# A change to a kernel

A Trainium2 kernel in Tile. Each change is traced through the code before it is run; then its result is given, and at the end why.

## The inputs

From the reference program:

~~~python
D_MODEL = 1024
BATCH = 1
SEQ = 1024
DEPTH = 1
CHUNK = 64
CONV_WIDTH = D_MODEL
CONV_GROUPS = 16
CONV_K = 3
LRU_WIDTH = D_MODEL
LRU_HEADS = 16
LRU_HEAD_DIM = LRU_WIDTH // LRU_HEADS
LRU_CONV_K = 4
LRU_C = 8.0
D_FF = ((-(-8 * D_MODEL // 3)) + 255) // 256 * 256
RMS_EPS = 1e-6
IN_WIDTHS = (CONV_WIDTH, CONV_WIDTH, CONV_WIDTH, LRU_WIDTH, LRU_WIDTH, D_MODEL, D_MODEL)
IN_TOTAL = sum(IN_WIDTHS)
SPLIT_POINTS = tuple(int(v) for v in np.cumsum(IN_WIDTHS)[:-1])
kernel_name = "hybrid_shortconv_rglru_gated_merge"
_drawn_inputs = setup_inputs
def setup_inputs(seed: int = 0) -> dict:
    key = jax.random.key(seed)
    ks = jax.random.split(key, 24)
    f32 = jnp.float32
    nrm = lambda k, shape, fan_in: jax.random.normal(k, shape, f32) * (fan_in ** -0.5)
    x = jax.random.normal(ks[0], (BATCH, SEQ, D_MODEL), f32)
    ln1_g = 1.0 + 0.02 * jax.random.normal(ks[1], (DEPTH, D_MODEL), f32)
    w_in = nrm(ks[2], (DEPTH, D_MODEL, IN_TOTAL), D_MODEL)
    conv_a_w = nrm(ks[3], (DEPTH, CONV_K, CONV_WIDTH), CONV_K)
    conv_b_w = nrm(ks[4], (DEPTH, LRU_CONV_K, LRU_WIDTH), LRU_CONV_K)
    conv_b_b = 0.02 * jax.random.normal(ks[5], (DEPTH, LRU_WIDTH), f32)
    lru_wa = nrm(ks[6], (DEPTH, LRU_HEADS, LRU_HEAD_DIM, LRU_HEAD_DIM), LRU_HEAD_DIM)
    lru_ba = 0.02 * jax.random.normal(ks[7], (DEPTH, LRU_WIDTH), f32)
    lru_wx = nrm(ks[8], (DEPTH, LRU_HEADS, LRU_HEAD_DIM, LRU_HEAD_DIM), LRU_HEAD_DIM)
    lru_bx = 0.02 * jax.random.normal(ks[9], (DEPTH, LRU_WIDTH), f32)
    u = jax.random.uniform(ks[10], (DEPTH, LRU_WIDTH), f32, 0.9, 0.999)
    s = u ** (1.0 / LRU_C)
    lru_lambda = jnp.log(s) - jnp.log1p(-s)
    w_out_a = nrm(ks[11], (DEPTH, CONV_WIDTH, D_MODEL), CONV_WIDTH)
    w_out_b = nrm(ks[12], (DEPTH, LRU_WIDTH, D_MODEL), LRU_WIDTH)
    gate_bias = 0.02 * jax.random.normal(ks[13], (DEPTH, 2, D_MODEL), f32)
    w_o = nrm(ks[14], (DEPTH, D_MODEL, D_MODEL), D_MODEL)
    ln2_g = 1.0 + 0.02 * jax.random.normal(ks[15], (DEPTH, D_MODEL), f32)
    w_ffn_gate = nrm(ks[16], (DEPTH, D_MODEL, D_FF), D_MODEL)
    w_ffn_up = nrm(ks[17], (DEPTH, D_MODEL, D_FF), D_MODEL)
    w_ffn_down = nrm(ks[18], (DEPTH, D_FF, D_MODEL), D_FF)
    final_g = 1.0 + 0.02 * jax.random.normal(ks[19], (D_MODEL,), f32)
    return {"x": x, "ln1_g": ln1_g, "w_in": w_in, "conv_a_w": conv_a_w,
            "conv_b_w": conv_b_w, "conv_b_b": conv_b_b, "lru_wa": lru_wa,
            "lru_ba": lru_ba, "lru_wx": lru_wx, "lru_bx": lru_bx,
            "lru_lambda": lru_lambda, "w_out_a": w_out_a, "w_out_b": w_out_b,
            "gate_bias": gate_bias, "w_o": w_o, "ln2_g": ln2_g,
            "w_ffn_gate": w_ffn_gate, "w_ffn_up": w_ffn_up,
            "w_ffn_down": w_ffn_down, "final_g": final_g}
def setup_inputs(seed=0):
    import zlib
    import numpy as np
    out = dict(_drawn_inputs(seed))
    spreads = {}
    factors = {'ln1_g': 2.743,
     'lru_ba': 59.662,
     'lru_bx': 54.703,
     'gate_bias': 8.0,
     'ln2_g': 12.072,
     'final_g': 8.047,
     'conv_b_b': 4.791}
    for name, (base, spread) in spreads.items():
        noise = np.random.default_rng([zlib.crc32(name.encode()), seed]).standard_normal(out[name].shape)
        drawn = base * np.exp(spread * noise) if base else spread * noise
        out[name] = __import__('jax').numpy.asarray(drawn.astype(out[name].dtype))
    for name, factor in factors.items():
        out[name] = (out[name] * factor).astype(out[name].dtype)
    return out
~~~

## The kernel

This version passes the check below.

~~~python
from collections import deque
from contextlib import ExitStack
import concourse.bass as bass
import concourse.tile as tile
from concourse import mybir
from concourse._compat import with_exitstack
F32 = mybir.dt.float32
F32R = mybir.dt.float32r
AF = mybir.ActivationFunctionType
ALU = mybir.AluOpType
P = 128
T = 1024
D = 1024
KT = D // P
HN = 512
H0, H1 = slice(0, HN), slice(HN, T)
NFF = 22
EPS = 1e-6
NF, NW, NRAW, NS, NT = 28, 6, 9, 5, 10
LEAD = 5
GROUPS = ((0, 3), (3, 3), (6, 4))
LAST = 20
PIECES = ((0, 512, (1, 4)), (512, 256, (1, 4, 6)), (768, 256, (1, 4, 6)))
FIN_AT, FIN_N = 2, 1
V_CA, V_CB, V_CBB, V_BA, V_BX, V_LAM = 0, 24, 56, 64, 72, 80
V_GA, V_GB, V_G1, V_G2, V_GF = 88, 96, 104, 112, 120
NV = 128
PRODS = {
    "P5": ("S1", "T1", "c", True),
    "P1": ("A11", "B11", "a", True),
    "P6": ("S2", "T2", "b", True),
    "P2": ("A12", "B21", "a", False),
    "P7": ("S3", "T3", "b", False),
    "P4": ("A22", "T4", "b", False),
    "P3": ("S4", "B22", "c", False),
}
FORMS = ("T1", "B11", "T2", "B21", "T3", "T4", "B22")
@with_exitstack
def trunk(ctx: ExitStack, tc: tile.TileContext, xT, w_first, w_std, w_in, w_ob, w_oa, w_o, w_gu, wd0, wd1, wd2, w_dl,
          lru, vec, out):
    nc = tc.nc
    cp = ctx.enter_context(tc.tile_pool(name="cp", bufs=1))
    sb = ctx.enter_context(tc.tile_pool(name="sb", bufs=1))
    dr = ctx.enter_context(tc.tile_pool(name="dr", bufs=1, space=bass.MemoryType.DRAM))
    pp = ctx.enter_context(tc.tile_pool(name="pp", bufs=2, space=bass.MemoryType.PSUM))
    cnt = [0]
    def nm(s):
        cnt[0] += 1
        return f"{s}{cnt[0]}"
    def form(s):
        return sb.tile([P, 2, HN], F32R, tag="f", name=nm(s), bufs=NF)
    def wide(s, dt=F32):
        return sb.tile([P, T], dt, tag="f", name=nm(s), bufs=NF)
    def wtile(s):
        return sb.tile([P, 2, HN], F32R, tag="w", name=nm(s), bufs=NW)
    def raw_t(s):
        return sb.tile([P, HN], F32, tag="raw", name=nm(s), bufs=NRAW)
    def sum_t(s, dt=F32):
        return sb.tile([P, HN], dt, tag="raw", name=nm(s), bufs=NRAW)
    pool = {"s": tc.tile_pool(name="lp", bufs=1)}
    pool["now"] = pool["s"].__enter__()
    def second_pool():
        pool["s"].__exit__(None, None, None)
        pool["now"] = ctx.enter_context(tc.tile_pool(name="vp", bufs=1))
        pool["late"] = True
    def half(s, dt=F32):
        if "late" in pool:
            return sum_t(s, dt)
        return pool["now"].tile([P, HN], dt, tag="s", name=nm(s), bufs=NS)
    def late_t(s):
        return pool["now"].tile([P, T], F32, tag="v", name=nm(s), bufs=2)
    def tt(s):
        return sb.tile([P, T], F32, tag="t", name=nm(s), bufs=NT)
    def bank(tag):
        return pp.tile([P, HN], F32, tag=tag, name=nm("ps" + tag), bufs=2)
    sc = cp.tile([P, NV], F32, name="sc")
    nc.gpsimd.dma_start(sc, vec)
    ones_r = cp.tile([P, P], F32R, name="ones_r")
    nc.vector.memset(ones_r.bitcast(F32), 1.0)
    epst = cp.tile([P, 1], F32, name="epst")
    nc.vector.memset(epst, EPS)
    def col(base, c):
        return sc[:, base + c : base + c + 1]
    def split(src, hi, lo):
        nc.scalar.activation(hi, src, AF.Copy)
        nc.vector.tensor_sub(lo, src, hi.bitcast(F32))
    def split_w(src, s, n=HN):
        w = wtile(s)
        split(src, w[:, 0, :n], w[:, 1, :n])
        return w
    def mm(o, l, r, start, stop):
        nc.tensor.matmul(o, lhsT=l, rhs=r, start=start, stop=stop, skip_group_check=True)
    def sum_split(S, banks, tile_of):
        for h, b in zip((H0, H1), banks):
            hi, lo = tile_of("shi"), tile_of("slo")
            split(S[:, h], hi, lo)
            for i, s in enumerate((lo, hi)):
                mm(b, ones_r, s, i == 0, i == 1)
    def rstd(pst, R, v, y):
        n = pst.shape[-1]
        if n > 256:
            nc.scalar.activation(y, pst, AF.Ln, scale=1.0 / D, bias=epst[:, 0:1])
            nc.scalar.activation(y, y, AF.Exp, scale=-0.5)
        else:
            nc.scalar.activation(y, pst, AF.Sqrt, scale=1.0 / D, bias=epst[:, 0:1])
        nc.vector.tensor_scalar(v, pst, 1.0 / D, EPS, op0=ALU.mult, op1=ALU.add)
        if n <= 256:
            nc.vector.reciprocal(y, y)
        nc.vector.tensor_mul(v, v, y)
        nc.vector.scalar_tensor_tensor(v, v, -0.5, y, op0=ALU.mult, op1=ALU.mult)
        nc.vector.scalar_tensor_tensor(R, v, 1.5, y, op0=ALU.add, op1=ALU.mult)
    def form_steps(y, F, qs):
        def keep(n, q, src):
            f = form(n.lower())
            split(src, f[:, 0, :], f[:, 1, :])
            F[n][q] = f
        def b11(q):
            a, b = y[2 * q], y[2 * q + 1]
            keep("B11", q, a[:, H0])
            nc.vector.tensor_sub(a[:, H0], a[:, H0], a[:, H1])
        ts = {}
        def b21(q):
            b = y[2 * q + 1]
            keep("B21", q, b[:, H0])
            nc.vector.tensor_sub(b[:, H0], b[:, H0], ts[q])
        def t2(q):
            a, b = y[2 * q], y[2 * q + 1]
            t = half("t2")
            nc.vector.tensor_add(t, b[:, H1], a[:, H0])
            keep("T2", q, t)
            ts[q] = t
        def t1(q):
            keep("T1", q, y[2 * q][:, H0])
        def t3(q):
            a, b = y[2 * q], y[2 * q + 1]
            nc.vector.tensor_sub(a[:, H1], a[:, H1], b[:, H1])
            keep("T3", q, a[:, H1])
        def t4(q):
            keep("T4", q, y[2 * q + 1][:, H0])
        def b22(q):
            keep("B22", q, y[2 * q + 1][:, H1])
        return [[lambda q=q, f=f: f(q) for q in qs] for f in (b11, t1, t2, b21, t3, t4, b22)]
    seq = []
    class Pair:
        def __init__(self, w, F, nk, ev, c11=None):
            self.w, self.F, self.nk, self.ev, self.c11 = w, F, nk, ev, c11
            self.wf = {}
            self.raw = None
            self.banks = {}
            self.before, self.after = {}, {}
    def add_stage(pairs, joined=True, late=False):
        for i, p in enumerate(pairs):
            plist.append(p)
            nk = p.nk
            if late and i == 0:
                order = [(x, 0, nk - 1) for x in ("P5", "P1", "P6")] + [(x, nk - 1, nk) for x in ("P5", "P1", "P6")]
                order += [(x, 0, nk) for x in ("P2", "P7")]
            else:
                order = [(x, 0, nk) for x in ("P5", "P1", "P6", "P2", "P7")]
            mine = [(p, x, a, b) for x, a, b in order]
            prev = add_stage.prev
            if prev is not None:
                ahead = i > 0 or joined
                for x in ("P4", "P3"):
                    if ahead:
                        seq.append(mine.pop(0))
                    seq.append((prev, x, 0, prev.nk))
            seq.extend(mine)
            add_stage.prev = p
    add_stage.prev = None
    plist = []
    def end_stages():
        seq.extend((add_stage.prev, x, 0, add_stage.prev.nk) for x in ("P4", "P3"))
    def load_w(p):
        if p.raw is not None:
            return
        p.raw = {}
        c = p.nk * P
        for n, i in (("S1", 2), ("A11", 0), ("A12", 1), ("A22", 3)):
            p.raw[n] = raw_t("raw")
            nc.sync.dma_start(p.raw[n][:, :c], p.w[:, i].rearrange("p k m -> p (k m)"))
        add_w(p, "S1", "S1", 3)
    def add_w(p, src, name, i):
        t = p.raw[src]
        nc.gpsimd.dma_start(t[:, : p.nk * P], p.w[:, i].rearrange("p k m -> p (k m)"), accum_op=ALU.add)
        p.raw[name] = t
    NEXT = {"S1": ("S2", 0), "S2": ("S4", 1), "A11": ("S3", 2)}
    def left_form(p, x):
        n = PRODS[x][0]
        if n in p.wf:
            return
        c = p.nk * P
        load_w(p)
        if n == "S1" and p is not plist[-1]:
            load_w(plist[plist.index(p) + 1])
        p.wf[n] = split_w(p.raw[n][:, :c], "w" + n.lower(), c)
        if n in NEXT:
            add_w(p, n, *NEXT[n])
    bg = deque()
    def tick(n=1):
        for _ in range(n):
            if bg:
                bg.popleft()()
    def product(p, x, k0, k1):
        wn, bn, tag, opens = PRODS[x]
        if tag not in p.banks:
            p.banks[tag] = bank(tag)
        b, w = p.banks[tag], p.wf[wn]
        for k in range(k0, k1):
            f = p.F[bn][k]
            for n, (i, j) in enumerate(((1, 0), (0, 1), (0, 0))):
                mm(b, w[:, i, k * P : (k + 1) * P], f[:, j, :],
                   opens and k == 0 and n == 0, k == p.nk - 1 and n == 2)
    def evacuate(p, x):
        b = p.banks
        if x == "P5":
            return
        if x == "P1":
            p.t = tt("ca"), tt("cb")
            nc.scalar.activation(p.t[1][:, H0], b["a"], AF.Copy)
        t0, t1 = p.t
        if x == "P6":
            nc.vector.tensor_sub(t0[:, H1], b["b"], t1[:, H0])
        if x == "P2":
            if p.c11:
                p.c11(t0[:, H0], b["a"])
            else:
                nc.scalar.activation(t0[:, H0], b["a"], AF.Copy)
        if x == "P7":
            nc.vector.tensor_sub(t1[:, H1], b["b"], t1[:, H0])
            nc.vector.tensor_sub(t1[:, H1], t1[:, H1], b["c"])
        if x == "P4":
            nc.vector.tensor_sub(t1[:, H0], b["b"], t1[:, H0])
        if x == "P3":
            nc.vector.tensor_sub(t0[:, H1], b["c"], t0[:, H1])
            p.ev(t0, t1)
    def new_forms(nk=4):
        return {n: [None] * nk for n in FORMS}
    def at_last(pair, y, F, qs):
        steps = form_steps(y, F, qs)
        order = ("P1", "P1", "P6", "P2", "P7", "P4", "P3")
        if len(qs) < len(F["B11"]):
            order = order[2:] + order[-1:] * 2
        for x, group in zip(order, steps):
            pair.after.setdefault(x, []).extend(group)
    dsa = [dr.tile([P, T], F32, name=f"dsa{c}") for c in range(KT)]
    dsb = [dr.tile([P, T], F32, name=f"dsb{c}") for c in range(KT)]
    dya = [dr.tile([P, T], F32, name=f"dya{c}") for c in range(KT)]
    dyb = [dr.tile([P, T], F32, name=f"dyb{c}") for c in range(KT)]
    dmb = [dr.tile([P, T], F32, name=f"dmb{c}") for c in range(KT)]
    dx2 = [dr.tile([P, T], F32, name=f"dx2{c}") for c in range(KT)]
    dmi = [dr.tile([P, T], F32, name=f"dmi{c}") for c in range(NFF)]
    lam = sc[:, V_LAM : V_LAM + 8]
    sp = cp.tile([P, 8], F32, name="sp")
    e1 = cp.tile([P, 8], F32, name="e1")
    e2 = cp.tile([P, 8], F32, name="e2")
    e3 = cp.tile([P, 8], F32, name="e3")
    cpos = cp.tile([P, 8], F32, name="cpos")
    cneg = cp.tile([P, 8], F32, name="cneg")
    def softplus():
        nc.scalar.activation(e1, lam, AF.Abs)
        nc.scalar.activation(e1, e1, AF.Exp, scale=-1.0)
        nc.gpsimd.tensor_scalar(e2, e1, 2.0, None, op0=ALU.add)
        nc.vector.reciprocal(e2, e2)
        nc.gpsimd.tensor_mul(e1, e1, e2)
        nc.gpsimd.tensor_mul(e2, e1, e1)
        nc.gpsimd.tensor_scalar(e3, e2, 2.0 / 17, 2.0 / 15, op0=ALU.mult, op1=ALU.add)
        for d in (13, 11, 9, 7, 5, 3, 1):
            nc.gpsimd.tensor_mul(e3, e3, e2)
            nc.gpsimd.tensor_scalar(e3, e3, 2.0 / d, None, op0=ALU.add)
        nc.gpsimd.tensor_mul(e3, e3, e1)
        nc.gpsimd.tensor_scalar(sp, lam, -1.0, 0.0, op0=ALU.mult, op1=ALU.max)
        nc.gpsimd.tensor_add(sp, sp, e3)
        nc.gpsimd.tensor_scalar(cpos, sp, 8.0, None, op0=ALU.mult)
        nc.gpsimd.tensor_scalar(cneg, sp, -8.0, None, op0=ALU.mult)
    def conv_taps(u, src, base, nk):
        for k in range(nk - 1):
            sh = nk - 1 - k
            nc.vector.scalar_tensor_tensor(
                u[:, sh:], src[:, : T - sh], base(k), u[:, sh:], op0=ALU.mult, op1=ALU.add
            )
    hs = [None] * KT
    def lru_steps(c, xb):
        st = {}
        def conv():
            u = tt("u")
            st["u"] = u
            nc.scalar.activation(u, xb, AF.Identity, scale=col(V_CB + 24, c), bias=col(V_CBB, c))
            conv_taps(u, xb, lambda k: col(V_CB + 8 * k, c), 4)
        def weights():
            r = raw_t("lraw")
            nc.sync.dma_start(r[:, : 2 * P], lru[c].rearrange("p g m -> p (g m)"))
            w = pool["now"].tile([P, 2, 2 * P], F32R, tag="lw", name=nm("lw"), bufs=1)
            split(r[:, : 2 * P], w[:, 0], w[:, 1])
            st["w"] = w[:, 0], w[:, 1]
        def gates(h):
            u = st["u"]
            if h is H0:
                weights()
            hi, lo = half("uh", F32R), half("ul", F32R)
            split(u[:, h], hi, lo)
            whi, wlo = st["w"]
            bs = bank("x"), bank("x")
            for g, b in enumerate(bs):
                gs = slice(g * P, (g + 1) * P)
                for n, (l, r) in enumerate(((wlo, hi), (whi, lo), (whi, hi))):
                    mm(b, l[:, gs], r, n == 0, n == 2)
            r, i = half("r"), half("i")
            nc.scalar.activation(r, bs[0], AF.Sigmoid, bias=col(V_BA, c))
            nc.scalar.activation(i, bs[1], AF.Sigmoid, bias=col(V_BX, c))
            st["r"], st["i"] = r, i
        def decay(h):
            r = st["r"]
            a, w = half("aa"), half("w")
            nc.scalar.activation(a, r, AF.Exp, scale=cneg[:, c : c + 1])
            nc.scalar.activation(r, r, AF.Tanh, scale=cpos[:, c : c + 1])
            nc.scalar.activation(w, a, AF.Square)
            nc.gpsimd.tensor_mul(st["i"], st["i"], st["u"][:, h])
            nc.vector.scalar_tensor_tensor(w, w, 1.0, r, op0=ALU.add, op1=ALU.mult)
            nc.scalar.activation(w, w, AF.Sqrt)
            st["a"], st["b"] = a, w
        def scan(h):
            u, a, w = st["u"], st["a"], st["b"]
            nc.vector.tensor_mul(w, w, st["i"])
            init = 0.0 if h is H0 else u[:, HN - 1 : HN]
            nc.vector.tensor_tensor_scan(u[:, h], a, w, init, op0=ALU.mult, op1=ALU.add)
            if h is H1:
                hs[c] = u
        return [conv, lambda: gates(H0), lambda: decay(H0), lambda: scan(H0),
                lambda: gates(H1), lambda: decay(H1), lambda: scan(H1)]
    def ev_xb(q):
        def f(t0, t1):
            for c, t in ((2 * q, t0), (2 * q + 1, t1)):
                bg.extend(lru_steps(c, t))
        return f
    def ev_g(q):
        def f(t0, t1):
            tick(100)
            nc.scalar.activation(t0[:, H1], t0[:, H1], AF.Gelu_apprx_tanh)
            nc.scalar.activation(t1, t1, AF.Gelu_apprx_tanh)
            for c, t in ((2 * q, t0), (2 * q + 1, t1)):
                nc.vector.tensor_mul(t, t, hs[c])
                nc.gpsimd.dma_start(dyb[c], t)
        return f
    def gate_done(c, t, base, dst):
        nc.scalar.activation(t, t, AF.Sigmoid, bias=col(base, c))
        nc.gpsimd.dma_start(dst[c], t)
    def ev_gate(q, base, dst):
        def f(t0, t1):
            nc.scalar.activation(t0[:, H1], t0[:, H1], AF.Sigmoid, bias=col(base, 2 * q))
            nc.gpsimd.dma_start(dst[2 * q], t0)
            gate_done(2 * q + 1, t1, base, dst)
        return f
    def c11_act(func, bias=None):
        def f(dst, src):
            if bias is None:
                nc.scalar.activation(dst, src, func)
            else:
                nc.scalar.activation(dst, src, func, bias=bias)
        return f
    cx = {}
    def ev_c(q):
        def f(t0, t1):
            cx[q] = t0, t1
        return f
    def ev_x(q):
        def f(t0, t1):
            for i, t in enumerate((t0, t1)):
                c, s = 2 * q + i, cx[q][i]
                nc.vector.tensor_mul(s, s, t)
                nc.scalar.activation(t, s, AF.Copy, scale=col(V_CA + 16, c))
                conv_taps(t, s, lambda k: col(V_CA + 8 * k, c), 3)
            cx[q] = t0, t1
        return f
    def ev_b(q):
        def f(t0, t1):
            for i, t in enumerate((t0, t1)):
                nc.vector.tensor_mul(t, t, cx[q][i])
                nc.gpsimd.dma_start(dya[2 * q + i], t)
        return f
    xs, wfs, h1 = [], [], []
    std = [[bank(t), bank(t)] for t in "abc"]
    sums = [bank("x"), bank("x")]
    for _ in range(10):
        nc.tensor.matmul(sums[0][:, :P], lhsT=ones_r, rhs=ones_r, start=True, stop=True)
    raws = []
    def load_first(k):
        x = tt("x")
        src = xT[k * P : (k + 1) * P, :]
        r = raw_t("raw")
        if k == 0:
            nc.sync.dma_start(x[:, H0], src[:, H0])
            nc.scalar.dma_start(r[:, : 3 * P], w_first[k])
            nc.sync.dma_start(x[:, H1], src[:, H1])
        else:
            nc.sync.dma_start(r[:, : 3 * P], w_first[k])
            nc.sync.dma_start(x, src)
        xs.append(x)
        raws.append(r)
    def std_mm(k, w, cols, banks):
        hi, lo = h1[k]
        for h, b in zip((H0, H1), banks):
            for n, (l, r) in enumerate(((1, hi), (0, lo), (0, hi))):
                r2 = r if n != 1 else lo
                mm(b, w[:, l, cols], (hi, lo, hi)[n][:, h], k == 0 and n == 0, k == KT - 1 and n == 2)
    LAG = 2
    S = wide("S")
    def first_mm(k):
        for n in range(3):
            std_mm(k, wfs[k], slice(n * P, (n + 1) * P), std[n])
    load_first(0)
    load_first(1)
    R = wide("R")
    for k in range(KT):
        if k + 2 < KT:
            load_first(k + 2)
        x = xs[k]
        wfs.append(split_w(raws[k][:, : 3 * P], "wf", 3 * P))
        hi, lo = wide("h", F32R), wide("h", F32R)
        for hh in ((H0, H1) if k == 0 else (slice(0, T),)):
            nc.scalar.activation(hi[:, hh], x[:, hh], AF.Copy, scale=col(V_G1, k))
            nc.vector.scalar_tensor_tensor(
                lo[:, hh], x[:, hh], col(V_G1, k), hi[:, hh].bitcast(F32), op0=ALU.mult, op1=ALU.subtract
            )
        h1.append((hi, lo))
        if k == 0:
            nc.scalar.activation(S, x, AF.Square)
        else:
            sq = wide("sq")
            nc.scalar.activation(sq, x, AF.Square)
            nc.vector.tensor_add(S, S, sq)
        if k == KT - 1:
            sum_split(S, sums, lambda s: wide(s, F32R)[:, :HN])
            for h, b in zip((H0, H1), sums):
                rstd(b, R[:, h], wide("v")[:, :HN], wide("y")[:, :HN])
        if k >= LAG:
            first_mm(k - LAG)
    for k in range(KT - LAG, KT):
        first_mm(k)
    F1 = new_forms()
    for k in range(KT):
        nc.vector.scalar_tensor_tensor(xs[k], xs[k], col(V_G1, k), R, op0=ALU.mult, op1=ALU.mult)
    steps = form_steps(xs, F1, range(4))
    def std_out(c, banks):
        g = wide("sg")
        for h, b in zip((H0, H1), banks):
            nc.vector.tensor_mul(g[:, h], b, R[:, h])
        gate_done(c, g, V_GA, dsa)
    last = [bank("x"), bank("x")]
    for i in range(2):
        r = raw_t("raw")
        nc.sync.dma_start(r, w_std[:, 4 * i : 4 * i + 4].rearrange("p k m -> p (k m)"))
        w = split_w(r, "ws")
        for k in range(4 * i, 4 * i + 4):
            std_mm(k, w, slice((k % 4) * P, (k % 4 + 1) * P), last)
    for c in range(3):
        std_out(c, std[c])
    std_out(3, last)
    softplus()
    pairs = []
    n_in = [0]
    def proj(ev, c11=None):
        pairs.append(Pair(w_in[n_in[0]], F1, 4, ev, c11))
        n_in[0] += 1
    for q in range(4):
        proj(ev_xb(q))
        proj(ev_c(q))
        proj(ev_x(q))
        proj(ev_b(q))
        proj(ev_g(q), c11_act(AF.Gelu_apprx_tanh))
    for q in range(2, 4):
        proj(ev_gate(q, V_GA, dsa), c11_act(AF.Sigmoid, col(V_GA, 2 * q)))
    for q in range(4):
        proj(ev_gate(q, V_GB, dsb), c11_act(AF.Sigmoid, col(V_GB, 2 * q)))
    add_stage(pairs)
    first_pair = pairs[0]
    def loads_before(pair, x, src, n0, n1, into):
        def f():
            for c in range(n0, n1):
                t = tt("y")
                nc.gpsimd.dma_start(t, src[c])
                into[c - n0] = t
        pair.before.setdefault(x, []).append(f)
    F2, y2 = new_forms(), [None] * KT
    pairs[-3].before.setdefault("P1", []).append(second_pool)
    loads_before(pairs[-2], "P7", dyb, 0, KT, y2)
    pairs[-1].before.setdefault("P1", []).append(lambda: at_last(pairs[-1], y2, F2, range(4)))
    def loaded(src, c0):
        ts = late_t("ld"), late_t("ld")
        for i, t in enumerate(ts):
            nc.gpsimd.dma_start(t, src[c0 + i])
        return ts
    def ev_ob(q):
        def f(t0, t1):
            for i, (t, s) in enumerate(zip((t0, t1), loaded(dsb, 2 * q))):
                nc.vector.tensor_mul(t, t, s)
                nc.gpsimd.dma_start(dmb[2 * q + i], t)
        return f
    pb = [Pair(w_ob[q], F2, 4, ev_ob(q)) for q in range(4)]
    add_stage(pb)
    F3, y3 = new_forms(), [None] * KT
    loads_before(pb[-2], "P7", dya, 0, KT, y3)
    pb[-1].before.setdefault("P1", []).append(lambda: at_last(pb[-1], y3, F3, range(4)))
    mg = [None] * KT
    F4 = new_forms()
    def ev_oa(q):
        def f(t0, t1):
            s = loaded(dsa, 2 * q)
            for i, t in enumerate((t0, t1)):
                nc.vector.tensor_mul(t, t, s[i])
            s = loaded(dmb, 2 * q)
            for i, t in enumerate((t0, t1)):
                nc.vector.tensor_add(t, t, s[i])
                mg[2 * q + i] = t
            if q == 3:
                for group in form_steps(mg, F4, (3,)):
                    for g in group:
                        g()
        return f
    pa_ = [Pair(w_oa[q], F3, 4, ev_oa(q)) for q in range(4)]
    add_stage(pa_)
    pa_[-1].before.setdefault("P1", []).append(lambda: at_last(pa_[-1], mg, F4, range(3)))
    F5, h2, S2 = new_forms(), [None] * KT, {}
    def ev_o(q):
        def f(t0, t1):
            xs_ = loaded([xT[m * P : (m + 1) * P, :] for m in range(KT)], 2 * q)
            for i, (t, x) in enumerate(zip((t0, t1), xs_)):
                m = 2 * q + i
                nc.vector.tensor_add(x, x, t)
                nc.scalar.activation(t, x, AF.Copy, scale=col(V_G2, m))
                h2[m] = t
                nc.gpsimd.dma_start(dx2[m], x)
                if m == 0:
                    S2[0] = pool["now"].tile([P, T], F32, name="S2")
                for h in (H0, H1):
                    if m == 0:
                        nc.scalar.activation(S2[0][:, h], x[:, h], AF.Square)
                    else:
                        sq = sum_t("sq")
                        nc.scalar.activation(sq, x[:, h], AF.Square)
                        nc.vector.tensor_add(S2[0][:, h], S2[0][:, h], sq)
            if q == 3:
                for group in form_steps(h2, F5, (3,)):
                    for g in group:
                        g()
        return f
    po = [Pair(w_o[q], F4, 4, ev_o(q)) for q in range(4)]
    add_stage(po, joined=False, late=True)
    po[-1].before.setdefault("P1", []).append(lambda: at_last(po[-1], h2, F5, range(3)))
    gs = {}
    def norm2():
        banks = [bank("x"), bank("x")]
        sum_split(S2[0], banks, lambda s: sum_t(s, F32R))
        for h, b in zip((H0, H1), banks):
            rstd(b, S2[0][:, h], sum_t("v"), sum_t("y"))
    def mul_r(eng, t):
        for h in (H0, H1):
            eng.tensor_mul(t[:, h], t[:, h], S2[0][:, h])
    def ev_fg(i):
        def f(t0, t1):
            for t in (t0, t1):
                mul_r(nc.vector, t)
                nc.scalar.activation(t, t, AF.Silu)
                mul_r(nc.vector, t)
            gs[0] = t0, t1
        return f
    def ev_fu(i):
        def f(t0, t1):
            for n, t in enumerate((t0, t1)):
                nc.vector.tensor_mul(t, t, gs[0][n])
                nc.gpsimd.dma_start(dmi[2 * i + n], t)
        return f
    pf = []
    for i in range(NFF // 2):
        pf.append(Pair(w_gu[2 * i], F5, 4, ev_fg(i)))
        pf.append(Pair(w_gu[2 * i + 1], F5, 4, ev_fu(i)))
    add_stage(pf, joined=False, late=True)
    pf[0].after.setdefault("P5", []).append(norm2)
    x2 = [None] * KT
    prev = pf
    pds = []
    for gi, ((q0, n), w) in enumerate(zip(GROUPS, (wd0, wd1, wd2))):
        F, y = new_forms(n), [None] * (2 * n)
        def ev_d(q, gi=gi):
            def f(t0, t1):
                for i, (t, s) in enumerate(zip((t0, t1), loaded(dx2, 2 * q))):
                    m = 2 * q + i
                    nc.vector.tensor_add(t, t, s)
                    if gi < len(GROUPS) - 1:
                        nc.gpsimd.dma_start(dx2[m], t)
                    else:
                        x2[m] = t
            return f
        loads_before(prev[-2], "P7", dmi, 2 * q0, 2 * (q0 + n), y)
        prev[-1].before.setdefault("P1", []).append(
            lambda p=prev[-1], y=y, F=F, n=n: at_last(p, y, F, range(n)))
        pds.append([Pair(w[q], F, n, ev_d(q)) for q in range(4)])
        add_stage(pds[-1])
        prev = pds[-1]
    end_stages()
    for group in steps[:2]:
        for g in group:
            g()
    order = [(p, x) for p, x, k0, k1 in seq]
    wi = [0]
    def feed(upto):
        while wi[0] < min(upto, len(order)):
            left_form(*order[wi[0]])
            wi[0] += 1
    feed(2)
    for group in steps[2:]:
        for g in group:
            g()
    for i, (p, x, k0, k1) in enumerate(seq):
        feed(i + 1 + LEAD)
        if k0 == 0:
            for f in p.before.pop(x, ()):
                f()
        product(p, x, k0, k1)
        if k1 == p.nk:
            evacuate(p, x)
            for f in p.after.pop(x, ()):
                f()
        tick(1)
    NL = NFF - LAST
    mids = []
    for j in range(LAST, NFF):
        t = tt("ml")
        nc.gpsimd.dma_start(t, dmi[j])
        hi, lo = wide("mh", F32R), wide("ml", F32R)
        split(t, hi, lo)
        mids.append((hi, lo))
    wl = []
    for g in range(KT // 2):
        r = raw_t("raw")
        nc.sync.dma_start(r, w_dl[g])
        wl.append(split_w(r, "wl"))
    def finish(o, n, pool, xs, ss):
        q = bank("x")[:, :n]
        for i, (hi, lo) in enumerate(ss):
            for j, s in enumerate((lo, hi)):
                mm(q, ones_r, s, i == 0 and j == 0, i == len(ss) - 1 and j == 1)
        Rp, v, y = (wide("r")[:, :n] for _ in range(3))
        rstd(q, Rp, v, y)
        tiles = {}
        def step(m):
            g = T // n
            if m % g == 0:
                tiles[0] = wide("o")
            i = m % g
            dst = tiles[0][:, i * n : (i + 1) * n]
            if m in pool:
                nc.gpsimd.tensor_mul(dst, xs[m], Rp)
            else:
                nc.vector.scalar_tensor_tensor(dst, xs[m], col(V_GF, m), Rp, op0=ALU.mult, op1=ALU.mult)
            if m % 2:
                dma = nc.sync if m % 4 == 1 else nc.scalar
                dma.dma_start(
                    out[(m - 1) * P : (m + 1) * P, o : o + n].rearrange("(i p) t -> p i t", p=P),
                    tiles[0][:, (i - 1) * n : (i + 1) * n].rearrange("p (i t) -> p i t", i=2),
                )
        return [lambda m=m: step(m) for m in range(KT)]
    pend, fsteps = None, []
    for o, n, pool in PIECES:
        S3 = wide("S3")[:, :n]
        xp, ss = [], []
        def sp2(s):
            hi, lo = wide("qh", F32R)[:, :n], wide("ql", F32R)[:, :n]
            split(s, hi, lo)
            ss.append((hi, lo))
        for m in range(KT):
            p = bank("abc"[m % 3])[:, :n]
            w = wl[m // 2]
            for i in range(NL):
                c0 = ((m % 2) * NL + i) * P
                hi, lo = mids[i]
                for z, (l, r) in enumerate(((1, hi), (0, lo), (0, hi))):
                    mm(p, w[:, l, c0 : c0 + P], r[:, o : o + n], i == 0 and z == 0, i == NL - 1 and z == 2)
            x = x2[m][:, o : o + n]
            nc.vector.tensor_add(x, x, p)
            xp.append(x)
            if m == 0:
                nc.scalar.activation(S3, x, AF.Square)
            else:
                q = wide("sq")[:, :n]
                nc.scalar.activation(q, x, AF.Square)
                nc.gpsimd.tensor_add(S3, S3, q)
                if m == KT - 1:
                    sp2(S3)
            if m in pool:
                nc.scalar.activation(x, x, AF.Copy, scale=col(V_GF, m))
            if m == FIN_AT and pend is not None:
                fsteps = finish(*pend)
            if m == KT - 1 or o + n < T:
                for _ in range(FIN_N if m < KT - 1 else len(fsteps)):
                    if fsteps:
                        fsteps.pop(0)()
        pend = (o, n, pool, xp, ss)
    for f in finish(*pend):
        f()
def kernel(x, ln1_g, w_in, conv_a_w, conv_b_w, conv_b_b, lru_wa, lru_ba, lru_wx, lru_bx, lru_lambda,
           w_out_a, w_out_b, gate_bias, w_o, ln2_g, w_ffn_gate, w_ffn_up, w_ffn_down, final_g):
    import numpy as np
    import concourse.bacc as bacc
    from concourse.bass_utils import run_bass_kernel_spmd
    def cols(a):
        a = np.asarray(a)
        return a.reshape(-1, KT, P).transpose(2, 0, 1).reshape(P, -1)
    def chunks(w):
        w = np.asarray(w)
        k, n = w.shape
        return w.reshape(k // P, P, n // P, P).transpose(2, 1, 0, 3)
    def paired(w, tiles, k0=0, nk=None):
        w = w[np.asarray(tiles)]
        nk = w.shape[2] // 2 if nk is None else nk
        w = w[:, :, 2 * k0 : 2 * (k0 + nk)]
        w = w.reshape(-1, 2, P, nk, 2, P).transpose(0, 2, 1, 4, 3, 5)
        return np.ascontiguousarray(w).reshape(-1, P, 4, nk, P)
    vec = np.concatenate(
        [cols(a) for a in (conv_a_w[0], conv_b_w[0], conv_b_b[0], lru_ba[0], lru_bx[0], lru_lambda[0],
                           gate_bias[0], ln1_g[0], ln2_g[0], final_g)], axis=1)
    wi = chunks(w_in[0])
    C_B, C_C, C_X, C_XB, C_G, C_GA, C_GB = range(0, 56, 8)
    first = np.ascontiguousarray(wi[C_GA : C_GA + 3].transpose(2, 1, 0, 3)).reshape(KT, P, 3 * P)
    tiles = []
    for q in range(4):
        for c in (C_XB, C_C, C_X, C_B, C_G):
            tiles += [c + 2 * q, c + 2 * q + 1]
    tiles += list(range(C_GA + 4, C_GA + 8)) + list(range(C_GB, C_GB + 8))
    wg, wu, wd = chunks(w_ffn_gate[0]), chunks(w_ffn_up[0]), chunks(w_ffn_down[0])
    pg, pu = paired(wg, range(NFF)), paired(wu, range(NFF))
    wdl = wd[:, :, LAST:].reshape(KT // 2, 2, P, NFF - LAST, P).transpose(0, 2, 1, 3, 4)
    wa, wx = np.asarray(lru_wa)[0], np.asarray(lru_wx)[0]
    lru = np.zeros((KT, P, 2, P), wa.dtype)
    for c in range(KT):
        for g, w in enumerate((wa, wx)):
            lru[c, :64, g, :64] = w[2 * c]
            lru[c, 64:, g, 64:] = w[2 * c + 1]
    arrays = {
        "xT": np.ascontiguousarray(np.asarray(x)[0].T),
        "w_first": first,
        "w_std": np.ascontiguousarray(wi[C_GA + 3]),
        "w_in": paired(wi, tiles),
        "w_ob": paired(chunks(w_out_b[0]), range(KT)),
        "w_oa": paired(chunks(w_out_a[0]), range(KT)),
        "w_o": paired(chunks(w_o[0]), range(KT)),
        "w_gu": np.ascontiguousarray(np.stack([pg, pu], axis=1)).reshape(NFF, P, 4, 4, P),
        "wd0": paired(wd, range(KT), *GROUPS[0]),
        "wd1": paired(wd, range(KT), *GROUPS[1]),
        "wd2": paired(wd, range(KT), *GROUPS[2]),
        "w_dl": np.ascontiguousarray(wdl).reshape(KT // 2, P, -1),
        "lru": lru,
        "vec": np.ascontiguousarray(vec),
    }
    nc = bacc.Bacc("TRN2", target_bir_lowering=False, num_devices=1)
    args = [nc.dram_tensor(f"in_{n}", a.shape, mybir.dt.from_np(a.dtype), kind="ExternalInput").ap()
            for n, a in arrays.items()]
    o = nc.dram_tensor("out_0", (D, T), F32, kind="ExternalOutput").ap()
    with tile.TileContext(nc) as tc:
        trunk(tc, *args, o)
    r = run_bass_kernel_spmd(nc, [{f"in_{n}": a for n, a in arrays.items()}], core_ids=[0])
    return np.ascontiguousarray(r.results[0]["out_0"].T)[None]
~~~

## The check

Each version is built for the chip and then run in the instruction-level simulator with its race detector on. The run must end, and the outputs must be finite and agree with the reference within bounds. A version can fail by a data race, a semaphore race, a deadlock, NaN or inf, wrong values, a read of memory that it has not written, or a refusal by the build. The simulator fills memory that was never written with NaN and refuses most reads of bytes that still belong to an earlier tile. Tile gives a tile its slot at its first write; tiles of one tag take their slots in the order in which the code first writes them, while other ready work may be reordered; a deadlock over slots is found when the kernel is built. The race detector takes semaphore waits and drains, with what follows from them, as order. Queue order serves between TensorE's matmuls and transposes, except in the row-tile case below; on another engine it does not order a compute instruction's write after an earlier compute instruction's read, whatever the distance. It also counts as data races, when nothing orders them, two engines on one PSUM bank and 32-partition quadrant, reads included; two matmuls from different row tiles of one tiling mode into one bank and quadrant; and two Pool instructions in which different Q7 cores both read or both write the same 16 partitions, the cores being counted from each operand's start partition. A wait on an engine's compute instruction covers its earlier compute instructions. Most reads of SBUF or PSUM bytes last written under another tensor's name are refused, padding included.

## Change 1, to the kernel above

~~~diff
--- before.py
+++ after.py
@@ -16,7 +16,7 @@
 H0, H1 = slice(0, HN), slice(HN, T)
 NFF = 22
 EPS = 1e-6
-NF, NW, NRAW, NS, NT = 28, 6, 9, 5, 10
+NF, NW, NRAW, NSUM, NS, NT = 28, 6, 6, 3, 5, 10
 LEAD = 5
 GROUPS = ((0, 3), (3, 3), (6, 4))
 LAST = 20
@@ -26,15 +26,15 @@
 V_GA, V_GB, V_G1, V_G2, V_GF = 88, 96, 104, 112, 120
 NV = 128
 PRODS = {
+    "P1": ("A11", "B11", "a", True),
     "P5": ("S1", "T1", "c", True),
-    "P1": ("A11", "B11", "a", True),
-    "P6": ("S2", "T2", "b", True),
+    "P6": ("S2", "T2", "b", False),
     "P2": ("A12", "B21", "a", False),
     "P7": ("S3", "T3", "b", False),
     "P4": ("A22", "T4", "b", False),
     "P3": ("S4", "B22", "c", False),
 }
-FORMS = ("T1", "B11", "T2", "B21", "T3", "T4", "B22")
+FORMS = ("B11", "T1", "T2", "B21", "T3", "T4", "B22")
 @with_exitstack
 def trunk(ctx: ExitStack, tc: tile.TileContext, xT, w_first, w_std, w_in, w_ob, w_oa, w_o, w_gu, wd0, wd1, wd2, w_dl,
           lru, vec, out):
@@ -56,10 +56,11 @@
     def raw_t(s):
         return sb.tile([P, HN], F32, tag="raw", name=nm(s), bufs=NRAW)
     def sum_t(s, dt=F32):
-        return sb.tile([P, HN], dt, tag="raw", name=nm(s), bufs=NRAW)
+        return sb.tile([P, HN], dt, tag="sum", name=nm(s), bufs=NSUM)
     pool = {"s": tc.tile_pool(name="lp", bufs=1)}
     pool["now"] = pool["s"].__enter__()
     def second_pool():
+        tick(1000)
         pool["s"].__exit__(None, None, None)
         pool["now"] = ctx.enter_context(tc.tile_pool(name="vp", bufs=1))
         pool["late"] = True
@@ -146,26 +147,30 @@
             self.w, self.F, self.nk, self.ev, self.c11 = w, F, nk, ev, c11
             self.wf = {}
             self.raw = None
+            self.classic = False
             self.banks = {}
             self.before, self.after = {}, {}
-    def add_stage(pairs, joined=True, late=False):
+    def add_stage(pairs, late=False):
         for i, p in enumerate(pairs):
             plist.append(p)
-            nk = p.nk
-            if late and i == 0:
-                order = [(x, 0, nk - 1) for x in ("P5", "P1", "P6")] + [(x, nk - 1, nk) for x in ("P5", "P1", "P6")]
-                order += [(x, 0, nk) for x in ("P2", "P7")]
-            else:
-                order = [(x, 0, nk) for x in ("P5", "P1", "P6", "P2", "P7")]
-            mine = [(p, x, a, b) for x, a, b in order]
+            full = [(p, x, 0, p.nk) for x in ("P1", "P5", "P6", "P2", "P7")]
             prev = add_stage.prev
-            if prev is not None:
-                ahead = i > 0 or joined
-                for x in ("P4", "P3"):
-                    if ahead:
-                        seq.append(mine.pop(0))
-                    seq.append((prev, x, 0, prev.nk))
-            seq.extend(mine)
+            end = [] if prev is None else [(prev, x, 0, prev.nk) for x in ("P4", "P3")]
+            if late and i < 2:
+                p.classic = True
+                part = [(p, x, 0, p.nk - 1) for x in ("P1", "P5", "P6")]
+                if i == 0:
+                    seq.extend(part[:2] + end[:1] + part[2:] + end[1:])
+                else:
+                    seq.extend(part)
+                    for o in pairs[:2]:
+                        seq.extend((o, x, o.nk - 1, o.nk) for x in ("P1", "P5", "P6"))
+                    a, b = ([(o, x, 0, o.nk) for x in ("P2", "P7")] for o in pairs[:2])
+                    seq.extend(a + b[:1] + end + b[1:])
+            elif end:
+                seq.extend(full[:2] + end[:1] + full[2:3] + end[1:] + full[3:])
+            else:
+                seq.extend(full)
             add_stage.prev = p
     add_stage.prev = None
     plist = []
@@ -174,28 +179,31 @@
     def load_w(p):
         if p.raw is not None:
             return
-        p.raw = {}
-        c = p.nk * P
-        for n, i in (("S1", 2), ("A11", 0), ("A12", 1), ("A22", 3)):
+        p.raw, p.sums = {}, {}
+        for n, i in (("A11", 0), ("A22", 3), ("A21", 2), ("A12", 1)):
             p.raw[n] = raw_t("raw")
-            nc.sync.dma_start(p.raw[n][:, :c], p.w[:, i].rearrange("p k m -> p (k m)"))
-        add_w(p, "S1", "S1", 3)
-    def add_w(p, src, name, i):
-        t = p.raw[src]
-        nc.gpsimd.dma_start(t[:, : p.nk * P], p.w[:, i].rearrange("p k m -> p (k m)"), accum_op=ALU.add)
-        p.raw[name] = t
-    NEXT = {"S1": ("S2", 0), "S2": ("S4", 1), "A11": ("S3", 2)}
+            nc.sync.dma_start(p.raw[n][:, : p.nk * P], p.w[:, i].rearrange("p k m -> p (k m)"))
     def left_form(p, x):
         n = PRODS[x][0]
         if n in p.wf:
             return
         c = p.nk * P
         load_w(p)
-        if n == "S1" and p is not plist[-1]:
+        if n == "A11" and p is not plist[-1]:
             load_w(plist[plist.index(p) + 1])
-        p.wf[n] = split_w(p.raw[n][:, :c], "w" + n.lower(), c)
-        if n in NEXT:
-            add_w(p, n, *NEXT[n])
+        r, s = p.raw, p.sums
+        def add(t, a, b):
+            nc.vector.tensor_add(t[:, :c], a[:, :c], b[:, :c])
+            s[n] = t
+        if n == "S1":
+            add(sum_t("s"), r["A21"], r["A22"])
+        if n == "S2":
+            add(s["S1"], s["S1"], r["A11"])
+        if n == "S4":
+            add(s["S2"], s["S2"], r["A12"])
+        if n == "S3":
+            add(sum_t("s"), r["A11"], r["A21"])
+        p.wf[n] = split_w((s[n] if n in s else r[n])[:, :c], "w" + n.lower(), c)
     bg = deque()
     def tick(n=1):
         for _ in range(n):
@@ -210,38 +218,54 @@
             f = p.F[bn][k]
             for n, (i, j) in enumerate(((1, 0), (0, 1), (0, 0))):
                 mm(b, w[:, i, k * P : (k + 1) * P], f[:, j, :],
-                   opens and k == 0 and n == 0, k == p.nk - 1 and n == 2)
+                   (opens or p.classic and x == "P6") and k == 0 and n == 0, k == p.nk - 1 and n == 2)
     def evacuate(p, x):
         b = p.banks
-        if x == "P5":
-            return
         if x == "P1":
             p.t = tt("ca"), tt("cb")
-            nc.scalar.activation(p.t[1][:, H0], b["a"], AF.Copy)
+            if p.classic:
+                nc.scalar.activation(p.t[1][:, H0], b["a"], AF.Copy)
+            else:
+                b["b"] = bank("b")
+                nc.scalar.activation(b["b"], b["a"], AF.Copy, scale=-1.0)
         t0, t1 = p.t
+        if x == "P5" and not p.classic:
+            nc.scalar.activation(t1[:, H1], b["c"], AF.Copy)
         if x == "P6":
-            nc.vector.tensor_sub(t0[:, H1], b["b"], t1[:, H0])
+            if p.classic:
+                nc.vector.tensor_sub(t0[:, H1], b["b"], t1[:, H0])
+            else:
+                nc.scalar.activation(t0[:, H1], b["b"], AF.Copy)
         if x == "P2":
             if p.c11:
-                p.c11(t0[:, H0], b["a"])
+                p.c11(0, t0[:, H0], b["a"])
             else:
                 nc.scalar.activation(t0[:, H0], b["a"], AF.Copy)
         if x == "P7":
-            nc.vector.tensor_sub(t1[:, H1], b["b"], t1[:, H0])
-            nc.vector.tensor_sub(t1[:, H1], t1[:, H1], b["c"])
+            if p.classic:
+                nc.vector.tensor_sub(t1[:, H1], b["b"], t1[:, H0])
+                nc.vector.tensor_sub(t1[:, H1], t1[:, H1], b["c"])
+            else:
+                nc.vector.tensor_sub(t1[:, H1], b["b"], t1[:, H1])
         if x == "P4":
-            nc.vector.tensor_sub(t1[:, H0], b["b"], t1[:, H0])
+            if p.classic:
+                nc.vector.tensor_sub(t1[:, H0], b["b"], t1[:, H0])
+            elif p.c11:
+                p.c11(1, t1[:, H0], b["b"])
+            else:
+                nc.scalar.activation(t1[:, H0], b["b"], AF.Copy)
         if x == "P3":
             nc.vector.tensor_sub(t0[:, H1], b["c"], t0[:, H1])
             p.ev(t0, t1)
     def new_forms(nk=4):
         return {n: [None] * nk for n in FORMS}
     def at_last(pair, y, F, qs):
-        steps = form_steps(y, F, qs)
-        order = ("P1", "P1", "P6", "P2", "P7", "P4", "P3")
-        if len(qs) < len(F["B11"]):
-            order = order[2:] + order[-1:] * 2
-        for x, group in zip(order, steps):
+        early = 2 if len(qs) < len(F["B11"]) else 4
+        for i, group in enumerate(form_steps(y, F, qs)):
+            x = ("P5", "P5", "P2" if early == 2 else "P6", "P2", "P7", "P4", "P3")[i]
+            if i < 2:
+                group, rest = group[:early], group[early:]
+                pair.after.setdefault("P2", []).extend(rest)
             pair.after.setdefault(x, []).extend(group)
     dsa = [dr.tile([P, T], F32, name=f"dsa{c}") for c in range(KT)]
     dsb = [dr.tile([P, T], F32, name=f"dsb{c}") for c in range(KT)]
@@ -273,8 +297,8 @@
         nc.gpsimd.tensor_add(sp, sp, e3)
         nc.gpsimd.tensor_scalar(cpos, sp, 8.0, None, op0=ALU.mult)
         nc.gpsimd.tensor_scalar(cneg, sp, -8.0, None, op0=ALU.mult)
-    def conv_taps(u, src, base, nk):
-        for k in range(nk - 1):
+    def conv_taps(u, src, base, nk, which=None):
+        for k in which or range(nk - 1):
             sh = nk - 1 - k
             nc.vector.scalar_tensor_tensor(
                 u[:, sh:], src[:, : T - sh], base(k), u[:, sh:], op0=ALU.mult, op1=ALU.add
@@ -286,7 +310,9 @@
             u = tt("u")
             st["u"] = u
             nc.scalar.activation(u, xb, AF.Identity, scale=col(V_CB + 24, c), bias=col(V_CBB, c))
-            conv_taps(u, xb, lambda k: col(V_CB + 8 * k, c), 4)
+            conv_taps(u, xb, lambda k: col(V_CB + 8 * k, c), 4, (0,))
+        def conv2():
+            conv_taps(st["u"], xb, lambda k: col(V_CB + 8 * k, c), 4, (1, 2))
         def weights():
             r = raw_t("lraw")
             nc.sync.dma_start(r[:, : 2 * P], lru[c].rearrange("p g m -> p (g m)"))
@@ -326,7 +352,7 @@
             nc.vector.tensor_tensor_scan(u[:, h], a, w, init, op0=ALU.mult, op1=ALU.add)
             if h is H1:
                 hs[c] = u
-        return [conv, lambda: gates(H0), lambda: decay(H0), lambda: scan(H0),
+        return [conv, conv2, lambda: gates(H0), lambda: decay(H0), lambda: scan(H0),
                 lambda: gates(H1), lambda: decay(H1), lambda: scan(H1)]
     def ev_xb(q):
         def f(t0, t1):
@@ -335,28 +361,28 @@
         return f
     def ev_g(q):
         def f(t0, t1):
-            tick(100)
-            nc.scalar.activation(t0[:, H1], t0[:, H1], AF.Gelu_apprx_tanh)
-            nc.scalar.activation(t1, t1, AF.Gelu_apprx_tanh)
-            for c, t in ((2 * q, t0), (2 * q + 1, t1)):
+            for t in (t0, t1):
+                nc.scalar.activation(t[:, H1], t[:, H1], AF.Gelu_apprx_tanh)
+            def step(c, t):
                 nc.vector.tensor_mul(t, t, hs[c])
                 nc.gpsimd.dma_start(dyb[c], t)
+            bg.extend(lambda c=c, t=t: step(c, t) for c, t in ((2 * q, t0), (2 * q + 1, t1)))
         return f
     def gate_done(c, t, base, dst):
         nc.scalar.activation(t, t, AF.Sigmoid, bias=col(base, c))
         nc.gpsimd.dma_start(dst[c], t)
     def ev_gate(q, base, dst):
         def f(t0, t1):
-            nc.scalar.activation(t0[:, H1], t0[:, H1], AF.Sigmoid, bias=col(base, 2 * q))
-            nc.gpsimd.dma_start(dst[2 * q], t0)
-            gate_done(2 * q + 1, t1, base, dst)
-        return f
-    def c11_act(func, bias=None):
-        def f(dst, src):
-            if bias is None:
+            for i, t in enumerate((t0, t1)):
+                nc.scalar.activation(t[:, H1], t[:, H1], AF.Sigmoid, bias=col(base, 2 * q + i))
+                nc.gpsimd.dma_start(dst[2 * q + i], t)
+        return f
+    def c11_act(func, base=None, q=0):
+        def f(i, dst, src):
+            if base is None:
                 nc.scalar.activation(dst, src, func)
             else:
-                nc.scalar.activation(dst, src, func, bias=bias)
+                nc.scalar.activation(dst, src, func, bias=col(base, 2 * q + i))
         return f
     cx = {}
     def ev_c(q):
@@ -365,18 +391,24 @@
         return f
     def ev_x(q):
         def f(t0, t1):
-            for i, t in enumerate((t0, t1)):
+            def step(i, t):
                 c, s = 2 * q + i, cx[q][i]
                 nc.vector.tensor_mul(s, s, t)
                 nc.scalar.activation(t, s, AF.Copy, scale=col(V_CA + 16, c))
-                conv_taps(t, s, lambda k: col(V_CA + 8 * k, c), 3)
-            cx[q] = t0, t1
+            def step2(i, t):
+                conv_taps(t, cx[q][i], lambda k: col(V_CA + 8 * k, 2 * q + i), 3)
+                if i == 1:
+                    cx[q] = t0, t1
+            for i, t in enumerate((t0, t1)):
+                bg.append(lambda i=i, t=t: step(i, t))
+                bg.append(lambda i=i, t=t: step2(i, t))
         return f
     def ev_b(q):
         def f(t0, t1):
-            for i, t in enumerate((t0, t1)):
+            def step(i, t):
                 nc.vector.tensor_mul(t, t, cx[q][i])
                 nc.gpsimd.dma_start(dya[2 * q + i], t)
+            bg.extend(lambda i=i, t=t: step(i, t) for i, t in enumerate((t0, t1)))
         return f
     xs, wfs, h1 = [], [], []
     std = [[bank(t), bank(t)] for t in "abc"]
@@ -469,9 +501,9 @@
         proj(ev_b(q))
         proj(ev_g(q), c11_act(AF.Gelu_apprx_tanh))
     for q in range(2, 4):
-        proj(ev_gate(q, V_GA, dsa), c11_act(AF.Sigmoid, col(V_GA, 2 * q)))
+        proj(ev_gate(q, V_GA, dsa), c11_act(AF.Sigmoid, V_GA, q))
     for q in range(4):
-        proj(ev_gate(q, V_GB, dsb), c11_act(AF.Sigmoid, col(V_GB, 2 * q)))
+        proj(ev_gate(q, V_GB, dsb), c11_act(AF.Sigmoid, V_GB, q))
     add_stage(pairs)
     first_pair = pairs[0]
     def loads_before(pair, x, src, n0, n1, into):
@@ -545,7 +577,7 @@
                         g()
         return f
     po = [Pair(w_o[q], F4, 4, ev_o(q)) for q in range(4)]
-    add_stage(po, joined=False, late=True)
+    add_stage(po, late=True)
     po[-1].before.setdefault("P1", []).append(lambda: at_last(po[-1], h2, F5, range(3)))
     gs = {}
     def norm2():
@@ -574,8 +606,8 @@
     for i in range(NFF // 2):
         pf.append(Pair(w_gu[2 * i], F5, 4, ev_fg(i)))
         pf.append(Pair(w_gu[2 * i + 1], F5, 4, ev_fu(i)))
-    add_stage(pf, joined=False, late=True)
-    pf[0].after.setdefault("P5", []).append(norm2)
+    add_stage(pf, late=True)
+    pf[1].after.setdefault("P6", []).append(norm2)
     x2 = [None] * KT
     prev = pf
     pds = []
@@ -611,14 +643,16 @@
     for group in steps[2:]:
         for g in group:
             g()
+    feed(LEAD + 1)
     for i, (p, x, k0, k1) in enumerate(seq):
-        feed(i + 1 + LEAD)
         if k0 == 0:
             for f in p.before.pop(x, ()):
                 f()
         product(p, x, k0, k1)
         if k1 == p.nk:
             evacuate(p, x)
+        feed(i + 2 + LEAD)
+        if k1 == p.nk:
             for f in p.after.pop(x, ()):
                 f()
         tick(1)
~~~

### Trace

1. The hunks, in order.
- Constants: `NRAW` 9 to 6, new `NSUM` = 3.
- `PRODS`/`FORMS`: P1 first; P6 no longer opens bank "b".
- `sum_t` leaves tag "raw" for its own tag "sum". `second_pool` first drains `bg`.
- `add_stage`: order P1, P5, P4(prev), P6, P3(prev), P2, P7; the first two pairs of a late stage are `classic`.
- `load_w`/`left_form`: four plain DMAs into "raw"; S1 to S4 built on VectorE in "sum" tiles, accumulating DMAs removed.
- `product`: start flag for classic P6.
- `evacuate`: ScalarE seeds bank "b" with -P1; P5, P6 and P4 copied by ScalarE.
- `at_last`: form groups attached to other products.
- `conv_taps` split; `ev_g`, `ev_x`, `ev_b` deferred to `bg`; `c11_act` takes an index.
- `norm2` moves to `pf[1]` after P6; `feed` moves behind `evacuate`.

2. Space. Before: 9 "raw" slots of 512 × 4 = 2048 bytes. After: 6 + 3 slots of the same size. PSUM keeps tags a, b, c, x at 2 banks each, 8 banks. Nothing grows.

3. Weight sums. Old S1 = block 2 + block 3, S2 = S1 + block 0, S4 = S2 + block 1, S3 = block 0 + block 2. New: `add(sum_t("s"), r["A21"], r["A22"])` is 2 + 3, S2 adds A11 (0), S4 adds A12 (1), S3 is A11 + A21. Each add writes `[:, :c]`, and the split reads `[:, :c]`. The sums agree. The removed DMAs take only Tile's own waits with them.

4. Does the seeded bank accumulate? `nc.scalar.activation(b["b"], b["a"], AF.Copy, scale=-1.0)` is an fp32 ScalarE write to PSUM, a legal operand. P6 then runs with start false. The Trainium skill, "PSUM — Partial Sum Buffer", states that ScalarE writes leave the written-bits alone, that such a matmul adds only where the bit is set, and warns that a non-zero seed is overwritten where it is clear. So the bits must be followed. `std = [[bank(t), bank(t)] for t in "abc"]` takes both "b" slots, and `std_mm` writes 128 partitions × 512 columns of each: all bits set. Later starts in "b" (classic P6) also write the whole bank. The bits therefore stay set through the pair loop and the seed is added to.

5. Algebra, non-classic. After P6, b = P6 - P1, copied to `t0[:, H1]` as before. After P7, `b - t1[:, H1]` = P6 + P7 - P1 - P5, with `t1[:, H1]` written at P5. After P4, b = P6 + P7 + P4 - P1, into `t1[:, H0]`. `c11(1, ...)` activates `t1[:, H0]`, `c11(0, ...)` activates `t0[:, H0]`, and the `ev` functions activate both H1 halves; pairs with `c11` are never classic. Every half is covered once.

6. Deferred steps. `bg` is first in, first out. For q = 0: 16 LRU steps, then `step(0), step2(0), step(1), step2(1)` of `ev_x`, then `ev_b`, then `ev_g`. `cx[q]` changes only in `step2(1)`, after its last old use; `hs[c]` is set before `ev_g`'s step; `conv2` precedes `gates(H0)`. `tick(1000)` empties the queue before pool "lp" closes and before `dyb` is loaded. The order holds.

7. Tag "sum" in the steady loop. One tile per pair carries S1, S2, S4 from the P5 form to the P3 form. Two such tiles overlap (prev and current). The S3 tile comes after prev's S4 split. Peak 2 of 3, no shortage from the weights alone.

8. Who else draws from "sum"? `half` has `if "late" in pool: return sum_t(s, dt)`. `second_pool` sets "late" before P1 of `pairs[-3]`. The first `form_steps(xs, ...)` runs earlier, on tag "s" with 5 slots, enough for its four `t2` tiles. From `at_last(pairs[-1], y2, F2, range(4))` onward, `t = half("t2")` takes a "sum" slot, where the passing version had 9 "raw" slots.

9. Run that `at_last`. `early` = 4, so group 2 (`t2`, q = 0..3) goes after P6 and group 3 (`b21`) after P2. In code order:
- `t2(0)`: `tensor_add(t, ...)` writes sum tile t0; `keep("T2", 0, t)` writes a form in tag "f"; `ts[0] = t`.
- `t2(1)`, `t2(2)`: t1, t2 and their forms. In the best case both weight-sum tiles are gone, and these three fill all 3 slots.
- `t2(3)`: t3 needs a fourth slot.
The last reader of t0 is `nc.vector.tensor_sub(b[:, H0], b[:, H0], ts[q])` in `b21(0)`.

10. Can `b21(0)` be moved ahead to free t0? Its subtraction overwrites `b[:, H0]`, so it follows `keep("B21", q, b[:, H0])`, which reads those bytes. That `keep` is the first write of a new "f" tile. Tiles of one tag are first written in code order, and the form T2(3) is written earlier in the code than B21(0). T2(3)'s first write, `activation(hi, src, AF.Copy)`, reads t3. The chain: t3 needs a free "sum" slot; the slot needs the subtraction of `b21(0)`, `b21(1)` or `b21(2)`; each needs its B21 form; each B21 form comes after form T2(3); that form needs t3. Four tiles must be live together in three slots. This is a cycle on every schedule.

11. The real count is tighter. With P6 at index i, `feed(i + 2 + LEAD)` has formed entries up to i + 6: P3(prev), P2, P7, P1 and P5 of `pb[0]`, P4. So S1 of `pb[0]` is written into "sum" ahead of t0 and is held to its own S4 form, and the tile of `pairs[-1]` is still awaiting S4. The same shortage returns at later `at_last` calls, `pb[-1]` (`range(4)`) and the last down group (n = 4) among them.

12. Tag "raw", 6 slots. At the A11 form of pair p the code has issued p's four, the next pair's four, and prev's A22 and A12 are unread: 10 in code order. The next pair's DMAs can wait, since prev's and p's tiles are freed by forms that need only "w" and "sum" slots. `lraw` queues behind them and the LRU holds "t" slots, so a cycle through the 10 "t" slots is possible; it was not run out, and it would be the same kind of fault.

13. Late stages. Banks: prev's P4 precedes `part[2:]` (P6 of pair 0) and prev's P3 precedes pair 1's P5, so "b" and "c" stay within 2 slots. `norm2` follows `ev_o(3)`, emitted at prev's P3, and precedes the first `ev_fg` at P3 of `pf[0]`. It adds two "sum" tiles at a time beside two held weight sums, more pressure, but later than step 10.

14. Weighing. The arithmetic, operands and seeded accumulation close. The cycle of step 10 is certain and rests only on printed lines and the first-write order of a tag; a deadlock over slots is found at the build, before any simulated value, race or written-bit matters. The version is expected to fail as a slot deadlock on tag "sum", at the `t2` group of the first late `at_last`, if no tighter tag stalls earlier.

Verdict before the run: it deadlocks (chance of passing: 6 in 100).

### Result

The version deadlocked.

~~~text
DeadlockException: Deadlock detected!
Tile ld834_5165 (needed by I-5167, InstDMACopy from kernel.py::523) is waiting for a slot of tag 'v' of pool 'vp' (bufs=2); all of that tag's slots are held by ld814_5026, ld815_5027.
Tile t2758_4677 (needed by I-4678, InstTensorTensor from kernel.py::130) is waiting for a slot of tag 'sum' of pool 'sb' (bufs=3); all of that tag's slots are held by s751_4646, t2754_4667, t2756_4672.
Tile raw741_4600 (needed by I-4601, InstDMACopy from kernel.py::185) is waiting for a slot of tag 'raw' of pool 'sb' (bufs=6); all of that tag's slots are held by raw712_4443, raw713_4445, raw714_4447, raw738_4594, raw739_4596, raw740_4598.
If the tiles on a line above must be live at the same time, raise bufs= for their tag or give some of them another tag.
  line 793, in kernel: with tile.TileContext(nc) as tc:
~~~

## Trying a fix

Steps 9 to 11: t2754_4667 and t2756_4672 await `b21`, s751_4646 is S1 of `pb[0]`, so t2758_4677 waits. Recomputing T2's two operands in `b21` frees each tile after its form. On "raw", two classic pairs need seven of 6 slots as the code stands, so S3's sum reuses A21.

~~~diff
--- before.py
+++ after.py
@@ -120,9 +120,9 @@
             keep("B11", q, a[:, H0])
             nc.vector.tensor_sub(a[:, H0], a[:, H0], a[:, H1])
-        ts = {}
         def b21(q):
-            b = y[2 * q + 1]
+            a, b = y[2 * q], y[2 * q + 1]
             keep("B21", q, b[:, H0])
-            nc.vector.tensor_sub(b[:, H0], b[:, H0], ts[q])
+            nc.vector.tensor_sub(b[:, H0], b[:, H0], b[:, H1])
+            nc.vector.tensor_sub(b[:, H0], b[:, H0], a[:, H0])
         def t2(q):
             a, b = y[2 * q], y[2 * q + 1]
@@ -130,5 +130,4 @@
             nc.vector.tensor_add(t, b[:, H1], a[:, H0])
             keep("T2", q, t)
-            ts[q] = t
         def t1(q):
             keep("T1", q, y[2 * q][:, H0])
@@ -203,5 +202,5 @@
             add(s["S2"], s["S2"], r["A12"])
         if n == "S3":
-            add(sum_t("s"), r["A11"], r["A21"])
+            add(r["A21"], r["A11"], r["A21"])
         p.wf[n] = split_w((s[n] if n in s else r[n])[:, :c], "w" + n.lower(), c)
     bg = deque()
~~~

Each `t2` tile now ends at its form, so one "sum" slot beside two weight sums serves all four. In the late stages the in-place S3 frees A11 early, leaving three tiles of each classic pair: 6 "raw" slots. `norm2` needs two "sum" tiles beside one weight sum, exactly 3. T4 is rounded differently, which should be harmless. The risk is the tight counts, including "raw" during the LRU steps, and values never yet simulated. Chance of passing: 77 in 100.

The patched version passed the check.

The run confirms that the version builds and that its values agree within bounds; it was not run on a chip. The patch cures the fault: no `t2` tile outlives its form. The patch recomputes nothing: `b21` subtracts T2's two operands one after the other, in place of their stored sum. It adds one VectorE subtraction per `b21`, and A21 stays held until the S3 split, where the add alone used to release it. The `add(r["A21"], ...)` line was never tested alone, so its need rests on the printed code.

## Why change 1 failed

The deciding rule is the check's own: tiles of one tag are first written in code order. The last reader of each `t2` tile stood behind a B21 form, which in tag "f" follows the T2 forms of all four q. Before the change, `sum_t` drew on the 9 slots of tag "raw", which covered those tiles.

The "raw" line of the message follows from "sum". By the order of the names, its holders are A11, A22 and A21 of `pb[0]` and of `pb[1]`. The S3 sum that would release A11 and A21 of `pb[0]` needs a "sum" tile first written after the `t2` tiles, and the A22 form comes behind the S3 form in tag "w".

The same rule gives another "raw" shortage, in the late stages, which the message does not show and which is read from the code. In a late stage S1 of the second pair needs A22 and A21 of that pair, and A11 takes its "raw" slot ahead of them. The first pair's A12 and A22 forms come later in tag "w", and a separate S3 tile would come later in tag "sum". An in-place S3 needs no new tile, so the first pair's A11 can be released.

On a chip. The build stops while the instructions are being ordered, so no program exists and nothing reaches a chip.

The trace in hindsight. Steps 8 to 10 decided it. Step 11 names the holder that makes the third `t2` stall, where step 9's best case has the fourth. The tile of `pairs[-1]`, which step 11 still counts, is not among the holders, so it was freed ahead of code order.

Step 12's claim that the next pair's DMAs can wait is false in a late stage, and step 13 looked only at banks and "sum" there. Step 12 also calls prev's A12 unread, though its own form comes earlier in the code; only the S4 add is still to read it, so the count of 10 stands. Step 13 also counts one weight sum too many beside `norm2`: `feed` has by then formed S4 of `pf[0]`, so only the weight sum of `pf[1]` must stay, and the two tiles of `norm2` fit in the 3 slots.

Step 12's cycle through the "t" slots was left open; no "t" line appears in the message, and the patched version passed. The patched version keeps `NRAW` = 6, `NSUM` = 3, the seeded bank of step 4 and `norm2` as the change placed it. No stage of the failing version was run.

To carry over. When a helper's tiles move to a new tag with fewer slots, list every caller, including indirect ones such as `half`, and count the tiles that must be live together. A tile whose last reader waits on a later first write in another tag cannot be freed until the tiles ahead of that write in its tag have been written.
